# A change to a kernel

A Trainium2 kernel in raw Bass. Each change is traced through the code before it is run; then its result is given, and at the end why.

## The inputs

From the reference program:

~~~python
D_MODEL = 1024
BATCH = 1
SEQ = 256
DEPTH = 2
ROPE_THETA = 10000.0
NORM_EPS = 1e-6
NEG_INF = -1e30
TINY = 1e-30
D_FF = 2816
Q_BLOCK = 128
MLA_HEADS = 8
MLA_NOPE = 64
MLA_ROPE = 32
MLA_V = 64
MLA_Q_LORA = 256
MLA_KV_LORA = 128
GLA_HEADS = 4
GLA_DK = 64
GLA_DV = 128
GLA_GATE_RANK = 16
GLA_GATE_TAU = 16.0
GLA_CHUNK = 64
NSA_HEADS = 16
NSA_KV_GROUPS = 4
NSA_HEAD_DIM = 64
NSA_CMP_LEN = 32
NSA_CMP_STRIDE = 16
NSA_CMP_HIDDEN = 128
NSA_SEL_LEN = 64
NSA_TOP_N = 16
NSA_WINDOW = 512
NSA_Q_BLOCK = 64
NSA_FORCE_SCORE = 1e4
HY_SPLITS = (MLA_Q_LORA, MLA_KV_LORA, MLA_ROPE, GLA_HEADS * GLA_DK, GLA_HEADS * GLA_DK,
             GLA_HEADS * GLA_DV, GLA_GATE_RANK, GLA_HEADS * GLA_DV)
HY_IN = sum(HY_SPLITS)
HY_OUT = MLA_HEADS * MLA_V + GLA_HEADS * GLA_DV
NSA_KV_WIDTH = NSA_KV_GROUPS * NSA_HEAD_DIM
NSA_SPLITS = (NSA_HEADS * NSA_HEAD_DIM,) + (NSA_KV_WIDTH,) * 6 + (NSA_HEADS * 3,)
NSA_IN = sum(NSA_SPLITS)
NSA_OUT = NSA_HEADS * NSA_HEAD_DIM
H_NA = 4
def setup_inputs(seed=0):
    out = dict(first_inputs(seed))
    for name, value in second_inputs(seed + 1).items():
        if name != "x":
            out[name + "_2"] = value
    return out
def setup_inputs(seed=0):
    import zlib
    import numpy as np
    out = dict(_drawn_inputs(seed))
    spreads = {}
    factors = {'mla_q_norm': 8.0,
     'mla_kv_norm': 5.238,
     'gla_out_norm': 5.513,
     'nsa_pos_k': 8.0,
     'q_norm_g_2': 5.713,
     'k_norm_g_2': 5.696,
     'norm2_g_2': 3.517,
     'conv_b_2': 5.088,
     'rpb_2': 4.168}
    for name, (base, spread) in spreads.items():
        noise = np.random.default_rng([zlib.crc32(name.encode()), seed]).standard_normal(out[name].shape)
        drawn = base * np.exp(spread * noise) if base else spread * noise
        out[name] = jnp.asarray(drawn.astype(out[name].dtype))
    for name, factor in factors.items():
        out[name] = (out[name] * factor).astype(out[name].dtype)
    return out
~~~

## The kernel

This version passes the check below. Parts that the changes do not touch are left out, as marked.

~~~python
from contextlib import ExitStack
import numpy as np
import concourse.bass as bass
from concourse import mybir
F32 = mybir.dt.float32
F32R = mybir.dt.float32r
BF16 = mybir.dt.bfloat16
I32 = mybir.dt.int32
ALU = mybir.AluOpType
ACT = mybir.ActivationFunctionType
X_AXIS = mybir.AxisListType.X
P = 128
S = 256
NT = S // P
D = 1024
KD = D // P
D_FF = 2816
STEPS = D_FF // 256
EPS = 1e-6
# ... lines 20 to 25 left out
NSPLIT = 3
# ... lines 27 to 30 left out
MLA_H, MLA_NOPE, MLA_ROPE, MLA_QK = 8, 64, 32, 96
# ... lines 32 to 35 left out
NS_IN = sum(NS_W.values())
# ... lines 37 to 52 left out
NSA_BLOCKS = [256] * 6 + [48] + [256] * 4
GLA_KV_BANKS = (4, 5, 2)
UQ_BANKS = ((0, 1), (3, 6))
G_BLOCK = 6
SEC_BLOCKS = [256] * 10
FFN_UNITS = 3 * STEPS
FFN_NORM = [0, 2, 3, 5, 7, 9]
N_PAR = 26
OUT_UNITS = 4
_at, U = 0, {}
# ... lines 63 to 66 left out
    U[_name] = _at
    _at += _n
N_UNITS = _at
TURN = {n: q for q, n in enumerate(["n0", "n1", "m0", "n2", "n3", "n4", "m1", "n5",
# ... lines 71 to 76 left out
for _s in FT_GROUPS:
    FT_G0[_s], FT_A0[_s], FT_D0[_s] = (sum(n[m] for m in FT_GROUPS if list(FT_GROUPS).index(m) < list(FT_GROUPS).index(_s))
                                       for n in (FT_GROUPS, FT_A, FT_D))
PROJ0 = {"hy": 0, "nsa": 8, "sec0": 19, "sec1": 29}
def out_tile(m, place):
    return (place + 4) % KD if m == 0 else place if m == 1 else KD - 1 - place
# ... lines 83 to 88 stand in the diff
                  ("cosax", 64), ("sinax", 64), ("ones", 128)]:
# ... lines 90 to 96 stand in the diff
        lo, hi = C[name]
        c[:, lo:hi] = np.asarray(a, np.float32).reshape(P, hi - lo)
    p = np.arange(P)
    put("ident", np.eye(P))
    put("ones", np.ones((P, P)))
# ... lines 102 to 132 left out
def build(nc, stream, consts, gains, conv, x, positions, pos_rows, cmp_w1, cmp_w2, final_gain, gla_gain,
          gla_a2, gla_ba, q_gain2, k_gain2, rpb2, out):
    ctx = ExitStack()
    with ctx:
        def sb(name, shape, dt=F32):
            return ctx.enter_context(nc.sbuf_tensor(name, shape, dt))
        def sem(name):
            return ctx.enter_context(nc.semaphore(name))
        bank = [ctx.enter_context(nc.psum_tensor(f"bank{i}", [P, 512], F32)) for i in range(8)]
# ... lines 142 to 144 left out
        X = sb("X", [P, NT, D])
        xt_hi = sb("xt_hi", [P, KD, S], F32R)
        xt_lo = sb("xt_lo", [P, KD, S], F32R)
        proj = sb("proj", [P, NT, NS_IN])
        work = sb("work", [P, 2 * 2048])
        QT = sb("QT", [P, 16 * S])
        KT = sb("KT", [P, 12 * S])
        O = sb("O", [P, NT, D])
# ... lines 153 to 156 left out
        gcol = sb("gcol", [P, N_GAIN])
# ... lines 158 to 173 left out
        rsin = sb("rsin", [P, 3, 48])
        rcos = sb("rcos", [P, 3, 48])
        neg_half = sb("neg_half", [P, 56])
# ... lines 177 to 182 stand in the diff
        o_ms = sb("o_ms", [P, NT])
        o_rstd = sb("o_rstd", [P, 3, NT])
        gate = sb("gate", [P, NT, 48])
        small = sb("small", [P, 4, 32])
# ... lines 187 to 197 stand in the diff
        unit_used = sem("unit_used")
        x_in = [sem(f"x_in{t}") for t in range(NT)]
        cst_in, gain_in, par_in = sem("cst_in"), sem("gain_in"), sem("par_in")
# ... lines 201 to 210 stand in the diff
        s_done, nm_done, exp_done, t_done = sem("s_done"), sem("nm_done"), sem("exp_done"), sem("t_done")
        pt_evac, pv_done = sem("pt_evac"), sem("pv_done")
        p_scaled = sem("p_scaled")
        o_copied, o_sum = sem("o_copied"), sem("o_sum")
        dve_own, act_own, pool_own = sem("dve_own"), sem("act_own"), sem("pool_own")
        const_ready, rope_arg, rope_tab = sem("const_ready"), sem("rope_arg"), sem("rope_tab")
        mla_sq, mla_ms, mla_rs, mla_cn, mla_tp, mla_ch, mla_cl, mla_q, mla_kv, mla_up = (
            sem("mla_" + n) for n in ("sq", "ms", "rs", "cn", "tp", "ch", "cl", "q", "kv", "up"))
        g_tp, g_ev, g_evd, g_z, g_ln, g_la, g_b, g_bt, g_d, g_e, g_qk, g_a, g_am, g_kt, g_kd, g_kv, g_st, g_o, \
            g_ms, g_rs, g_sr, g_ot, g_sq = (sem("g_" + n) for n in (
                "tp", "ev", "evd", "z", "ln", "la", "b", "bt", "d", "e", "qk", "a", "am", "kt", "kd", "kv", "st",
                "o", "ms", "rs", "sr", "ot", "sq"))
        c_w, c_dup, c_tp, c_m, c_h, c_b, c_hid, c_kc, c_kr, c_kt, c_kcT, c_s, c_sc, c_e, c_p, c_pt, c_pe, \
            c_gate, c_gt = (sem("c_" + n) for n in (
                "w", "dup", "tp", "m", "h", "b", "hid", "kc", "kr", "kt", "kcT", "s", "sc", "e", "p", "pt", "pe",
                "gate", "gt"))
        b_in = sem("b_in")
        e_sq, e_ms, e_rs, e_m, e_mr = (sem("e_" + n) for n in ("sq", "ms", "rs", "m", "mr"))
        o_part, o_added = sem("o_part"), sem("o_added")
        f_in = sem("f_in")
        stored = sem("stored")
        block = ctx.enter_context(nc.Block())
        def ffn_unit(f, kind, s):
            u0 = U[f"ffn{f}"]
            if kind == "d":
                return u0 + (FFN_UNITS - 1 if s == STEPS - 1 else 3 * s + 4)
            g = u0 if s == 0 else u0 + 3 * s - 1
            return g if kind == "g" else g + 1
        def ffn_steps(eng, f, triple):
            triple(f, 0, None)
            triple(f, 1, None)
            with eng.Fori(0, 4) as i:
                triple(f, 2, i)
                triple(f, 3, i)
# ... lines 245 to 250 stand in the diff
        LOW, HIGH, BOTH = slice(0, 64), slice(64, 128), slice(0, MLA_QK)
        heads = {}
        heads["mla"] = [dict(q=h, k=8 + h, rows=BOTH, causal=True,
                             v=lambda kt, h=h: work[:, 2048 + kt * 1024 + h * 128 + 64:2048 + kt * 1024 + h * 128 + 128])
# ... lines 255 to 305 left out
        def nsa_keys(ps, g):
            lo, hi = 8 + 4 * (g - 4), 9 + 4 * (g - 4)
# ... lines 308 to 397 left out
        def _(sp):
# ... lines 399 to 415 left out
            for l in range(2):
                for j, row in enumerate((q_gain2[l, 1, :], k_gain2[l, 1, :], q_gain2[l, 0, :], k_gain2[l, 0, :])):
                    for rows in (LOW, HIGH):
                        sp.dma_start(gain_col[rows, j, l:l + 1], row.unsqueeze(1)).then_inc(par_in, 16)
# ... lines 420 to 427 left out
            sp.wait_ge(x_upd, 4 * 11)
            sp.dma_start(out[0].rearrange("(t p) d -> p t d", p=P), X[:, :, :]).then_inc(stored, 16)
            sp.wait_ge(stored, 16)
# ... lines 431 to 445 stand in the diff
                for t in range(NT):
                    dst = out_bank[:, t * 256:t * 256 + width]
                    for k in range(KD):
# ... lines 449 to 451 left out
                        cols = slice(k * 256, k * 256 + width)
# ... lines 453 to 455 left out
                ins.then_inc(unit_used, 1)
            def gates(u, dst):
                pe.wait_ge(lo_done, u + 1)
                sl = u % NSPLIT
                for k in range(KD):
                    cols = slice(k * 256, k * 256 + 48)
# ... lines 462 to 478 left out
            def mix_out(m):
                u0 = U[f"mix{m}"]
                turn = TURN[f"m{m}"]
                for c in range(OUT_UNITS):
# ... lines 483 to 488 left out
                    for j, t, half in order:
# ... lines 490 to 493 left out
                        cols = slice(j * D + half * 512, j * D + half * 512 + 512)
# ... lines 495 to 501 left out
            def ffn_gu(f, kind, s, i):
# ... lines 503 to 506 left out
                turn = TURN[f"n{FFN_NORM[f]}"]
                for j in range(2):
                    for k in range(KD):
                        if s == 0 and kind == "g" and j == 0:
                            pe.wait_ge(xtl, 8 * turn + k + 1)
                        cols = slice(k * 256 + j * P, k * 256 + (j + 1) * P)
# ... lines 513 to 517 left out
            def ffn_down(f, s, i):
# ... lines 519 to 521 left out
                pe.wait_ge(hl_done, on(f * STEPS + s + 1, 2, i))
# ... lines 523 to 525 left out
                for j, t, half in order:
                    tok = slice(j * S + t * P, j * S + (t + 1) * P)
                    cols = slice(j * D + half * 512, j * D + half * 512 + 512)
# ... lines 529 to 534 left out
                ins.then_inc(unit_used, 1)
            def triple(f, s, i):
                if s >= 2:
# ... lines 538 to 543 stand in the diff
                ffn_steps(pe, f, triple)
                ffn_down(f, STEPS - 1, None)
            def feature_major(stage, lo=0, hi=None):
                a0, d0 = FT_A0[stage], FT_D0[stage]
                for g, (srcs, rows, _) in list(enumerate(ft_groups(stage)))[lo:hi]:
# ... lines 549 to 618 left out
            def sec_mixer(l):
                stage = f"sec{l}"
                u0, p0, j0, turn = U[f"sec_in{l}"], PROJ0[stage], JOB0[stage], TURN[f"n{6 + 2 * l}"]
# ... lines 622 to 1030 left out
        def _(act):
            own = [0]
            def link(ins):
                own[0] += 1
                ins.then_inc(act_own, 1)
                act.wait_ge(act_own, own[0])
            def split(u, i=None):
                if u >= N_UNITS:
                    return
                sl = u % NSPLIT
                act.wait_ge(raw_in[sl], on(16 * (u // NRAW + 1), 32, i))
# ... lines 1042 to 1068 stand in the diff
                        before(c)
                    split(u0 + c + NSPLIT)
                    act.wait_ge(unit_used, u0 + c + 1)
# ... lines 1072 to 1080 stand in the diff
                stage = f"sec{l}"
                u0, p0, j0 = U[f"sec_in{l}"], PROJ0[stage], JOB0[stage]
                jobs, g0 = heads[stage], FT_G0[stage]
# ... lines 1084 to 1091 stand in the diff
                    if n:
                        act.wait_ge(e_ms, 3 * l + n)
                    for t in range(NT):
                        act.activation(work[:, t * m * 64:(t + 1) * m * 64], proj[:, t, col:col + m * 64],
                                       ACT.Square).then_inc(e_sq, 1)
                def tiles(g):
                    act.wait_ge(ft_ps, g0 + g + 1)
# ... lines 1099 to 1108 left out
                def exponentials(m):
                    for i in (2 * m, 2 * m + 1):
# ... lines 1111 to 1113 left out
                        for qt in range(NT):
                            act.activation(p_of(i, qt, 0, S), bank[SEC_S[i % 2]][:, qt * S:(qt + 1) * S], ACT.Exp,
                                           bias=negmax[:, i % 4, qt:qt + 1],
                                           accum_out=sums[:, i % 4, qt:qt + 1]).then_inc(exp_done, 1)
# ... lines 1118 to 1204 left out
            def mix_out(m):
                for c in range(OUT_UNITS - 2):
                    split(U[f"mix{m}"] + c + NSPLIT)
            def triple(f, s, i):
                par = s % 2
                split(ffn_unit(f, "g", s) + NSPLIT, i)
# ... lines 1211 to 1225 stand in the diff
                act.wait_ge(mul_done, on(f * STEPS + s + 1, 2, i))
                act.activation(h_hi[:, par, :], h_f, ACT.Copy).then_inc(hh_done, 1)
                if last:
                    split(ffn_unit(f, "u", s) + NSPLIT)
# ... lines 1230 to 1233 left out
            def feature_major(stage, lo=0, hi=None):
                g0 = FT_G0[stage]
                for g, (srcs, rows, dst) in list(enumerate(ft_groups(stage)))[lo:hi]:
                    if g % 2:
                        continue
                    act.wait_ge(ft_ps, g0 + g + 1)
# ... lines 1240 to 1251 left out
            def attention(stage):
                jobs, j0 = heads[stage], JOB0[stage]
                def exponentials(i):
# ... lines 1255 to 1258 left out
                    for qt in range(NT):
                        n = ncols(job, qt)
                        act.activation(p_of(i, qt, 0, n), bank[S_BANKS[i % 4]][:, qt * S:qt * S + n], ACT.Exp,
                                       bias=negmax[:, i % 4, qt:qt + 1],
                                       accum_out=sums[:, i % 4, qt:qt + 1]).then_inc(exp_done, 1)
# ... lines 1264 to 1277 left out
            def hybrid_step(c):
                if c == 3:
# ... lines 1280 to 1285 left out
                    for n, (col, w) in enumerate(((HY_CQ, 256), (HY_CKV, 128))):
                        for t in range(NT):
                            act.activation(prob[:, 0:w], proj[:, t, col:col + w], ACT.Square,
                                           accum_out=ss[:, 8 + 2 * n + t:9 + 2 * n + t]).then_inc(mla_sq, 1)
# ... lines 1290 to 1295 left out
                if c == 5:
                    act.wait_ge(g_b, 1)
                    act.activation(gla_b, bank[6][:, :], ACT.Copy, scale=1.0 / 16.0).then_inc(g_bt, 1)
                    for k in range(3):
                        act.wait_ge(mla_tp, 1 if k < 2 else 2)
                        src = bank[4][:, k * S:(k + 1) * S] if k < 2 else bank[5][:, 0:S]
                        act.activation(ct_hi[:, k, :], src, ACT.Copy, scale=gcol[:, G_Q + k:G_Q + k + 1]).then_inc(mla_ch, 1)
# ... lines 1303 to 1306 left out
                    act.activation(gla_ed, gla_d, ACT.Exp, scale=-1.0).then_inc(g_e, 1)
                if c == 6:
                    act.wait_ge(g_kt, 1)
                    act.activation(gla_kdt, bank[6][:, :], ACT.Copy).then_inc(g_kd, 1)
            def nsa_step(c):
                if c == 5:
                    for m, b in enumerate((4, 5)):
                        act.wait_ge(c_b, m + 1)
                        dst = hid[m].rearrange("p (g n) -> p g n", g=4)[:, :, 0:NCMP]
                        src = bank[b][:, 0:60].rearrange("p (g n) -> p g n", g=4)
# ... lines 1317 to 1324 stand in the diff
            def nsa_exp(c):
                if c == 9:
                    act.wait_ge(c_sc, 1)
                    act.activation(pc, sc, ACT.Exp).then_inc(c_e, 1)
            def pair_out(stage, pair):
                if pair is None:
                    return
# ... lines 1332 to 1340 stand in the diff
            act.activation(rsin[:, :, :], red[:, :, :], ACT.Sin).then_inc(rope_tab, 1)
            act.activation(rcos[:, :, :], tmp48[:, :, :], ACT.Sin).then_inc(rope_tab, 1)
            norm(1)
            project("hy", U["hy_in"], HY_BLOCKS, hybrid_step)
            act.wait_ge(pj_evac, 8)
            act.wait_ge(g_kd, 1)
            act.activation(gla_sr.rearrange("p (t n) -> p t n", t=2), proj[:, :, HY_GR:HY_GR + 512],
                           ACT.Silu).then_inc(g_sr, 1)
            act.wait_ge(unit_used, U["uq"] + 1)
            for t in range(NT):
                for c0, n in ((0, 512), (512, 256)):
                    act.activation(prob[:, t * 768 + c0:t * 768 + c0 + n], bank[UQ_BANKS[t][c0 // 512]][:, 0:n], ACT.Copy,
                                   scale=float(MLA_QK) ** -0.5).then_inc(mla_q, 1)
# ... lines 1354 to 1363 left out
            for t in range(NT):
                for half in range(2):
                    act.activation(work[:, 2048 + t * 1024 + half * 512:2048 + t * 1024 + half * 512 + 512],
                                   bank[2 * t + half][:, :], ACT.Copy).then_inc(mla_kv, 1)
            for k in range(4):
                act.wait_ge(g_ot, k // 2 + 1)
                act.activation(xt_hi[:, k, :], bank[4 + k // 2][:, (k % 2) * S:(k % 2 + 1) * S],
                               ACT.Copy).then_inc(xth, 1)
# ... lines 1372 to 1376 left out
            norm(3)
            ffn(2)
            norm(4)
            project("nsa", U["nsa_in"], NSA_BLOCKS, nsa_step, nsa_exp)
            attention("nsa")
# ... lines 1382 to 1388 stand in the diff
                norm(7 + 2 * l)
                ffn(4 + l)
        @block.vector
        def _(dve):
            own = [0]
            def link(ins):
                own[0] += 1
                ins.then_inc(dve_own, 1)
                dve.wait_ge(dve_own, own[0])
            def split(u, i=None):
                if u >= N_UNITS:
                    return
                sl = u % NSPLIT
                dve.wait_ge(hi_done, on(u + 1, 6, i))
                dve.tensor_tensor(w_lo[:, sl, :], raw[:, sl, :], w_hi[:, sl, :].bitcast(F32),
# ... lines 1404 to 1437 stand in the diff
                        before(c)
                    split(u0 + c + NSPLIT)
                    if after:
                        after(c)
            def sec_mixer(l):
                stage = f"sec{l}"
                u0, j0 = U[f"sec_in{l}"], JOB0[stage]
                jobs, g0 = heads[stage], FT_G0[stage]
                groups = ft_groups(stage)
                def head_sums(n):
# ... lines 1448 to 1451 left out
                    dve.tensor_scalar(head_rms(ms, n), head_rms(ss, n), 1.0 / 64, EPS, ALU.mult,
                                      ALU.add).then_inc(e_ms, 1)
# ... lines 1454 to 1467 left out
                def scale(m):
# ... lines 1469 to 1481 left out
                def out_lo(place):
# ... lines 1483 to 1486 left out
                    hi = xt_hi[:, place, :].bitcast(F32)
# ... lines 1488 to 1555 left out
                split(u0 + 14)
            def update_x(scale, first_bank, turn, last_unit):
                scale = scale if isinstance(scale, list) else [scale] * NT
# ... lines 1559 to 1566 stand in the diff
                    dst = X[:, t, half * 512:(half + 1) * 512]
                    dve.scalar_tensor_tensor(dst, bank[first_bank + j][:, :], scale[t], dst, ALU.mult,
                                             ALU.add).then_inc(x_upd, 1)
            def mix_out(m):
                u0 = U[f"mix{m}"]
# ... lines 1572 to 1592 stand in the diff
                    ins.then_inc(cv_done, 1)
                dve.wait_ge(actg_done, on(f * STEPS + s + 1, 2, i))
                dve.wait_ge(unit_used, on(ffn_unit(f, "u", s) + 1, 6, i))
                if f or s:
                    dve.wait_ge(hl_done, on(f * STEPS + s, 2, i))
                dve.tensor_tensor(h_f, act_g[:, par, :], bank[2 * par + 1][:, :], ALU.mult).then_inc(mul_done, 1)
                dve.wait_ge(hh_done, on(f * STEPS + s + 1, 2, i))
                dve.tensor_tensor(h_lo[:, par, :], h_f, h_hi[:, par, :].bitcast(F32), ALU.subtract).then_inc(hl_done, 1)
                if last:
                    split(ffn_unit(f, "u", s) + NSPLIT)
                if s and not last:
# ... lines 1604 to 1610 stand in the diff
                    if g % 2 == 0:
                        continue
                    dve.wait_ge(ft_ps, g0 + g + 1)
                    if stage == "nsa" and g == 5:
# ... lines 1615 to 1620 left out
            def attention(stage):
# ... lines 1622 to 1631 left out
                def lo_part(pair):
                    if pair is None:
                        return
                    place = pair + (4 if stage == "mla" else 0)
# ... lines 1636 to 1638 left out
                def scale(i):
# ... lines 1640 to 1755 left out
            def nsa_rotate(c):
                b = c - 1 if c < 7 else c
                if b in (2, 3, 4, 5, 7, 8):
                    dve.wait_ge(pj_evac, PROJ0["nsa"] + b + 1)
                    at = sum(NSA_BLOCKS[:b])
# ... lines 1761 to 1764 left out
            def compressed_scores():
                dve.wait_ge(c_s, 2)
                s4 = sc.rearrange("p (t h n) -> p t h n", t=2, n=32)
                add = const("cmp_add").rearrange("p (t n) -> p t n", t=2)
# ... lines 1769 to 1775 left out
            def compressed_probabilities():
# ... lines 1777 to 1782 left out
                dve.tensor_reduce(small[:, 2, :], pc.rearrange("p (h n) -> p h n", n=32), X_AXIS,
                                  ALU.add).then_inc(c_p, 1)
# ... lines 1785 to 1787 left out
                dve.wait_ge(c_gate, 1)
# ... lines 1789 to 1794 left out
                dve.tensor_tensor(pc3, pc3, small[:, 1, :].unsqueeze(2).to_broadcast([P, 32, 32]),
                                  ALU.mult).then_inc(c_p, 1)
            dve.wait_ge(cst_in, 16)
            dve.tensor_copy(ident_b[:, :], ident)
# ... lines 1799 to 1807 stand in the diff
            for rows in (slice(0, 16), slice(64, 80)):
                link(dve.memset(gain_col[rows, 0:2, :], 1.0))
            link(dve.tensor_copy(pos_f[:, :], pos_i[:, :]))
            fr = const("freq")
# ... lines 1812 to 1869 left out
            for k in range(4):
                dve.wait_ge(xth, 8 * TURN["m0"] + 2 * (k // 2) + 2)
                dve.tensor_tensor(xt_lo[:, k, :], bank[4 + k // 2][:, (k % 2) * S:(k % 2 + 1) * S],
                                  xt_hi[:, k, :].bitcast(F32), ALU.subtract).then_inc(xtl, 1)
# ... lines 1874 to 1878 left out
            norm(3)
            ffn(2)
            norm(4)
            project(U["nsa_in"], NSA_BLOCKS, nsa_rotate, nsa_step)
            attention("nsa")
# ... lines 1884 to 1897 stand in the diff
                dve.wait_ge(e_mr, 3 * l + 3)
                update_x([o_rstd[:, 2, t:t + 1] for t in range(NT)], 0, (6, 8)[l], U[f"mix{2 + l}"] + OUT_UNITS - 1)
                norm(7 + 2 * l)
                ffn(4 + l)
        @block.gpsimd
        def _(pool):
            own = [0]
            def link(ins):
                own[0] += 1
                ins.then_inc(pool_own, 1)
                pool.wait_ge(pool_own, own[0])
# ... lines 1909 to 1917 stand in the diff
                        for h in range(4):
                            at = rpb2[l, h, 7 - (2 * qt + r2), 15:16]
                            src = bass.AP(tensor=at.tensor, offset=at.offset - (GRID - 1), ap=[[1, 64], [31, 4], [1, 64]])
                            pool.dma_start(na_bias[64 * r2:64 * r2 + 64, qt, h, :], src).then_inc(b_in, 16)
            link(pool.memset(neg_half[:, :], -0.5))
            norm(0)
            norm(1)
            pool.wait_ge(pj_evac, 3)
# ... lines 1926 to 1930 left out
            inv_sqrt(8, 4).then_inc(mla_rs, 1)
            pool.wait_ge(g_ms, 1)
            inv_sqrt(16, 8).then_inc(g_rs, 1)
# ... lines 1934 to 1949 left out
            for b in (2, 3, 4, 5, 7, 8):
                pool.wait_ge(pj_evac, p0 + b + 1)
                at = sum(NSA_BLOCKS[:b])
# ... lines 1953 to 1975 left out
def _stream(a):
# ... lines 1977 to 1992 left out
    def reorder(w, widths, order):
        at = dict(zip(widths, np.cumsum([0] + list(widths.values()))))
# ... lines 1995 to 2010 left out
def _lay_out(a):
    def cols(v):
        return np.ascontiguousarray(v.reshape(-1, P).T)
# ... lines 2014 to 2020 stand in the diff
    places[:, 0], places[:, 1] = pos[:P], pos[P:]
    for g in range(NS_GR):
# ... lines 2023 to 2043 left out
~~~

## The check

Each version is built for the chip and then run in the instruction-level simulator with its race detector on. The run must end, and the outputs must be finite and agree with the reference within bounds. A version can fail by a data race, a semaphore race, a deadlock, NaN or inf, wrong values, a read of memory that it has not written, or a refusal by the build. The simulator fills memory that was never written with NaN and refuses most reads of bytes that still belong to an earlier tile.

## Change 1, to the kernel above

~~~diff
--- before.py
+++ after.py
@@ -83,6 +83,11 @@
 NORM_STAGE = ["ffn0", "hy_in", "ffn1", "ffn2", "nsa_in", "ffn3", "sec_in0", "ffn4", "sec_in1", "ffn5"]
 def rms_turn(n):
     return n + (1 if n >= 6 else 0)
+def x_turn(n):
+    return n if n <= 6 else n + 1
+def xt_bank(n, k):
+    return (2 if n in (1, 3, 4, 6, 8) else 4) + k // 2
+FFN_OF_NORM = {0: 0, 2: 1, 3: 2, 5: 3, 7: 4, 9: 5}
 _c, C = 0, {}
 for _name, _n in [("ident", 128), ("flip", 128), ("block_tri", 128), ("causal", 128), ("dil", 2 * 256), ("na_mask", 64),
                   ("cmp_add", 64), ("cmp_01", 64), ("freq", 48), ("cos1", 16), ("sin1", 16),
@@ -90,7 +95,7 @@
     C[_name] = (_c, _c + _n)
     _c += _n
 N_CONST = _c
-G_NORM, G_OUT, G_Q, G_KV, N_GAIN = 0, 80, 96, 98, 99
+G_NORM, G_OUT, G_Q, G_KV, G_FINAL, N_GAIN = 0, 80, 96, 98, 99, 107
 def shape_constants():
     c = np.zeros((P, N_CONST), np.float32)
     def put(name, a):
@@ -177,6 +182,11 @@
         ss = sb("ss", [P, 56])
         ms = sb("ms", [P, 56])
         rstd = sb("rstd", [P, 56])
+        x_rstd = sb("x_rstd", [P, 11, NT])
+        half_rstd = sb("half_rstd", [P, 4, NT])
+        rstd_diag = sb("rstd_diag", [P, NT, P])
+        rstd_row = sb("rstd_row", [P, S])
+        fg_col = sb("fg_col", [P, KD])
         negmax = sb("negmax", [P, 4, 2])
         sums = sb("sums", [P, 4, 2])
         rsum = sb("rsum", [P, 4, 2])
@@ -187,11 +197,12 @@
         def const(name):
             return cst[:, C[name][0]:C[name][1]]
         ident = const("ident")
-        xn = work[:, 0:2048].rearrange("p (t d) -> p t d", t=NT)
+        squared = work[:, 0:2048].rearrange("p (t d) -> p t d", t=NT)
         na_bias = work[:, 2048:4096].rearrange("p (t h s) -> p t h s", t=NT, h=4)
         act_g = QT[:, 0:1024].rearrange("p (b n) -> p b n", b=2)
         h_f = QT[:, 1024:1536]
         conv_y = QT[:, 1536:2560].rearrange("p (b n) -> p b n", b=2)
+        g_scaled = QT[:, 2560:3584].rearrange("p (b n) -> p b n", b=2)
         qk = QT[:, :].rearrange("p (h s) -> p h s", s=S)
         raw_in = [sem(f"raw_in{i}") for i in range(NRAW)]
         hi_done, lo_done = sem("hi_done"), sem("lo_done")
@@ -201,10 +212,11 @@
         x_upd = sem("x_upd")
         x_part = sem("x_part")
         sq_done, ms_done, rstd_done = sem("sq_done"), sem("ms_done"), sem("rstd_done")
-        xn0, xn1 = sem("xn0"), sem("xn1")
+        diag_done, row_ps, gs_done = sem("diag_done"), sem("row_ps"), sem("gs_done")
         xt_ps, xth, xtl = sem("xt_ps"), sem("xth"), sem("xtl")
         actg_done, mul_done, hh_done, hl_done = sem("actg_done"), sem("mul_done"), sem("hh_done"), sem("hl_done")
         cv_mid, cv_left, cv_done = sem("cv_mid"), sem("cv_left"), sem("cv_done")
+        fg_done = sem("fg_done")
         pj_evac = sem("pj_evac")
         ft_ready_d, ft_ready_p = sem("ft_ready_d"), sem("ft_ready_p")
         ft_ps, ft_a, ft_d = sem("ft_ps"), sem("ft_a"), sem("ft_d")
@@ -245,6 +257,8 @@
             triple(f, 10, None)
         def on(n, per, i):
             return n if i is None else i * per + n
+        def norm_gain(n, k):
+            return fg_col[:, k:k + 1] if n == 6 else gcol[:, G_NORM + 8 * n + k:G_NORM + 8 * n + k + 1]
         def tap(l, n, s, j, i):
             c = on(2 * s + j, 4, i)
             return ccol[:, l, n, c:c + 1] if i is None else ccol[:, l, n, bass.ds(c, 1)]
@@ -431,15 +445,22 @@
         @block.tensor
         def _(pe):
             def norm(n):
-                pe.wait_ge(xn0, n + 1)
+                r = x_turn(n)
                 for t in range(NT):
                     for k in range(KD):
-                        if t == 1 and k % 4 == 0:
-                            pe.wait_ge(xn1, 2 * n + k // 4 + 1)
+                        if k % 4 == 0 and r:
+                            pe.wait_ge(x_upd, 4 * r - 3 + 2 * t + k // 4)
+                        elif k == 0:
+                            pe.wait_ge(x_in[t], 16)
                         at = ((k % 2) * 2 + t) * P
-                        ins = pe.transpose(bank[4 + k // 2][:, at:at + P], xn[:, t, k * P:(k + 1) * P], ident)
+                        ins = pe.transpose(bank[xt_bank(n, k)][:, at:at + P], X[:, t, k * P:(k + 1) * P], ident)
                         if t == 1 and k % 2:
                             ins.then_inc(xt_ps, 1)
+            def row_of_rstd(f):
+                pe.wait_ge(diag_done, f + 1)
+                for t in range(NT):
+                    ins = pe.matmul(bank[7][:, t * P:(t + 1) * P], const("ones"), rstd_diag[:, t, :], start=True, stop=True)
+                ins.then_inc(row_ps, 1)
             def token_major(u, name, width, out_bank, first_turn):
                 pe.wait_ge(lo_done, u + 1)
                 sl = u % 3
@@ -538,6 +559,8 @@
                     pe.wait_ge(mul_done, on(f * STEPS + s - 1, 2, i))
                 ffn_gu(f, "g", s, i)
                 ffn_gu(f, "u", s, i)
+                if s == 0:
+                    row_of_rstd(f)
                 if s:
                     ffn_down(f, s - 1, i)
             def ffn(f):
@@ -1042,27 +1065,37 @@
                 if u >= NSPLIT:
                     act.wait_ge(unit_used, on(u - NSPLIT + 1, 6, i))
                 act.activation(w_hi[:, sl, :], raw[:, sl, :], ACT.Copy).then_inc(hi_done, 1)
-            def squares(r):
-                for q in range(4):
-                    t, half = q // 2, slice(q % 2 * 512, q % 2 * 512 + 512)
+            def squares(r, t):
+                for q in (2 * t, 2 * t + 1):
+                    half = slice(q % 2 * 512, q % 2 * 512 + 512)
                     if r:
                         act.wait_ge(x_upd, 4 * r - 3 + q)
                     else:
                         act.wait_ge(x_in[t], 16)
-                    act.activation(xn[:, t, half], X[:, t, half], ACT.Square, accum_out=ss[:, q:q + 1]).then_inc(sq_done, 1)
-            def norm(n, between=None):
-                r = rms_turn(n)
-                squares(r)
-                if between:
-                    between()
+                    act.activation(squared[:, t, half], X[:, t, half], ACT.Square,
+                                   accum_out=ss[:, q:q + 1]).then_inc(sq_done, 1)
+            def norm(n):
+                r, u = x_turn(n), U[NORM_STAGE[n]]
+                if n:
+                    split(u + 1)
+                else:
+                    act.wait_ge(gain_in, 16)
+                squares(r, 0)
+                if n == 6:
+                    act.wait_ge(fg_done, 1)
                 for k in range(KD):
                     act.wait_ge(xt_ps, 4 * n + k // 2 + 1)
-                    g = G_NORM + 8 * n + k
-                    act.activation(xt_hi[:, k, :], bank[4 + k // 2][:, (k % 2) * S:(k % 2 + 1) * S], ACT.Copy,
-                                   scale=gcol[:, g:g + 1]).then_inc(xth, 1)
-                if n:
-                    for ahead in (2, 1):
-                        split(U[NORM_STAGE[n]] + NSPLIT - ahead)
+                    act.activation(xt_hi[:, k, :], bank[xt_bank(n, k)][:, (k % 2) * S:(k % 2 + 1) * S], ACT.Copy,
+                                   scale=norm_gain(n, k)).then_inc(xth, 1)
+                if n == 0:
+                    split(0)
+                squares(r, 1)
+                if n == 6:
+                    squares(7, 0)
+                    squares(7, 1)
+                if n == 0:
+                    split(1)
+                split(u + 2)
             def project(stage, u0, blocks, after=None, before=None):
                 for c, width in enumerate(blocks):
                     if before:
@@ -1072,9 +1105,13 @@
                     if stage == "nsa" and c == G_BLOCK:
                         act.activation(gate_t, bank[c % 4][0:48, 0:S], ACT.Copy).then_inc(pj_evac, 1)
                         continue
-                    src = bank[c % 4][:, :].rearrange("p (t n) -> p t n", t=2)
-                    at = sum(blocks[:c])
-                    act.activation(proj[:, :, at:at + width], src[:, :, 0:width], ACT.Copy).then_inc(pj_evac, 1)
+                    r, at = {"hy": 1, "nsa": 4}[stage], sum(blocks[:c])
+                    if c == 0:
+                        act.wait_ge(rstd_done, r + 1)
+                    for t in range(NT):
+                        ins = act.activation(proj[:, t, at:at + width], bank[c % 4][:, t * 256:t * 256 + width], ACT.Copy,
+                                             scale=x_rstd[:, r, t:t + 1])
+                    ins.then_inc(pj_evac, 1)
                     if after:
                         after(c)
             def sec_mixer(l):
@@ -1084,8 +1121,13 @@
                 groups = ft_groups(stage)
                 def evac(c):
                     act.wait_ge(unit_used, u0 + c + 1)
-                    act.activation(proj[:, :, c * 256:(c + 1) * 256], bank[c % 2][:, :].rearrange("p (t n) -> p t n", t=2),
-                                   ACT.Copy).then_inc(pj_evac, 1)
+                    r = rms_turn(6 + 2 * l)
+                    if c == 0:
+                        act.wait_ge(rstd_done, r + 1)
+                    for t in range(NT):
+                        ins = act.activation(proj[:, t, c * 256:(c + 1) * 256], bank[c % 2][:, t * 256:(t + 1) * 256],
+                                             ACT.Copy, scale=x_rstd[:, r, t:t + 1])
+                    ins.then_inc(pj_evac, 1)
                 def head_squares(n):
                     col, m, _, last, _ = SEC_KINDS[n]
                     act.wait_ge(pj_evac, p0 + last + 1)
@@ -1211,15 +1253,15 @@
                 last = s == STEPS - 1
                 if not last:
                     split(ffn_unit(f, "u", s) + NSPLIT, i)
-                act.wait_ge(unit_used, on(ffn_unit(f, "u", s) + 1, 6, i))
+                act.wait_ge(gs_done, on(f * STEPS + s + 1, 2, i))
                 if s >= 2:
                     act.wait_ge(mul_done, on(f * STEPS + s - 1, 2, i))
                 if f < 4:
-                    act.activation(act_g[:, par, :], bank[2 * par][:, :], ACT.Silu).then_inc(actg_done, 1)
+                    act.activation(act_g[:, par, :], g_scaled[:, par, :], ACT.Silu).then_inc(actg_done, 1)
                 else:
                     l = f - 4
                     for j in range(2):
-                        act.activation(conv_y[:, par, j * S:(j + 1) * S], bank[2 * par][:, j * S:(j + 1) * S],
+                        act.activation(conv_y[:, par, j * S:(j + 1) * S], g_scaled[:, par, j * S:(j + 1) * S],
                                        ACT.Identity, scale=tap(l, 1, s, j, i), bias=tap(l, 3, s, j, i)).then_inc(cv_mid, 1)
                     act.wait_ge(cv_done, on(l * STEPS + s + 1, 2, i))
                     act.activation(act_g[:, par, :], conv_y[:, par, :], ACT.Gelu).then_inc(actg_done, 1)
@@ -1317,8 +1359,10 @@
                         act.activation(dst, src, ACT.Silu, bias=small[:, 0, m:m + 1]).then_inc(c_hid, 1)
                 if c == 7:
                     act.wait_ge(c_gt, 1)
-                    act.activation(gate[:, :, :], bank[G_BLOCK % 4][:, S:S + 96].rearrange("p (t n) -> p t n", t=NT),
-                                   ACT.Sigmoid).then_inc(c_gate, 1)
+                    for t in range(NT):
+                        ins = act.activation(gate[:, t, :], bank[G_BLOCK % 4][:, S + t * 48:S + (t + 1) * 48],
+                                             ACT.Sigmoid, scale=x_rstd[:, 4, t:t + 1])
+                    ins.then_inc(c_gate, 1)
                     feature_major("nsa", 0, 4)
                 if c == 9:
                     feature_major("nsa", 4)
@@ -1332,9 +1376,7 @@
                 act.wait_ge(pv_done, JOB0[stage] + (pair + 1) * JOBS_PER_PAIR[stage])
                 act.activation(xt_hi[:, pair + (4 if stage == "mla" else 0), :], bank[4 + pair % 2][:, 0:S],
                                ACT.Copy).then_inc(xth, 1)
-            norm(0, lambda: (split(0), act.wait_ge(gain_in, 16)))
-            for u in range(1, NSPLIT):
-                split(u)
+            norm(0)
             ffn(0)
             act.wait_ge(par_in, 16 * N_PAR)
             act.wait_ge(rope_arg, 1)
@@ -1382,7 +1424,6 @@
             mix_out(1)
             norm(5)
             ffn(3)
-            squares(6)
             for l in range(2):
                 norm(6 + 2 * l)
                 sec_mixer(l)
@@ -1404,34 +1445,43 @@
                                   ALU.subtract).then_inc(lo_done, 1)
             def mean_squares(lo, n, scale):
                 return dve.tensor_scalar(ms[:, lo:lo + n], ss[:, lo:lo + n], scale, EPS, ALU.mult, ALU.add)
-            def mean(r, t):
-                dve.wait_ge(sq_done, 4 * r + 2 * t + 1)
-                link(dve.tensor_scalar(ms[:, t:t + 1], ss[:, 2 * t:2 * t + 1], 1.0 / D, EPS, ALU.mult, ALU.add))
-                dve.wait_ge(sq_done, 4 * r + 2 * t + 2)
-                dve.scalar_tensor_tensor(ms[:, t:t + 1], ss[:, 2 * t + 1:2 * t + 2], 1.0 / D, ms[:, t:t + 1], ALU.mult,
+            def mean(r):
+                dve.wait_ge(sq_done, 4 * r + 4)
+                link(dve.tensor_scalar(ms[:, 0:NT], ss[:, 0:4:2], 1.0 / D, EPS, ALU.mult, ALU.add))
+                dve.scalar_tensor_tensor(ms[:, 0:NT], ss[:, 1:4:2], 1.0 / D, ms[:, 0:NT], ALU.mult,
                                          ALU.add).then_inc(ms_done, 1)
-            def norm(n, between=None):
-                r = rms_turn(n)
-                if n in (0, 6):
-                    mean(r, 0)
-                dve.wait_ge(rstd_done, 2 * r + 1)
-                dve.tensor_scalar(xn[:, 0, :], X[:, 0, :], rstd[:, 0:1], None, ALU.mult).then_inc(xn0, 1)
-                mean(r, 1)
-                dve.wait_ge(rstd_done, 2 * r + 2)
-                for half in (slice(0, 512), slice(512, D)):
-                    dve.tensor_scalar(xn[:, 1, half], X[:, 1, half], rstd[:, 1:2], None, ALU.mult).then_inc(xn1, 1)
-                if between:
-                    between()
-                q, g0 = TURN[f"n{n}"], G_NORM + 8 * n
+            def final_norm():
+                mean(6)
+                dve.wait_ge(rstd_done, 7)
+                dve.wait_ge(f_in, 16)
+                dve.wait_ge(xt_ps, 4 * 7)
+                for t in range(NT):
+                    dve.scalar_tensor_tensor(X[:, t, :], X[:, t, :], x_rstd[:, 6, t:t + 1], O[:, 0, :], ALU.mult,
+                                             ALU.mult).then_inc(x_upd, 2)
+            def norm(n):
+                r, u = rms_turn(n), U[NORM_STAGE[n]]
+                q = TURN[f"n{n}"]
                 for k in range(KD):
-                    dve.wait_ge(xth, 8 * q + 2 * (k // 2) + 2)
-                    src = bank[4 + k // 2][:, (k % 2) * S:(k % 2 + 1) * S]
+                    dve.wait_ge(xth, 8 * q + k + 1)
+                    src = bank[xt_bank(n, k)][:, (k % 2) * S:(k % 2 + 1) * S]
                     hi = xt_hi[:, k, :].bitcast(F32)
-                    dve.scalar_tensor_tensor(xt_lo[:, k, :], src, gcol[:, g0 + k:g0 + k + 1], hi,
+                    dve.scalar_tensor_tensor(xt_lo[:, k, :], src, norm_gain(n, k), hi,
                                              ALU.mult, ALU.subtract).then_inc(xtl, 1)
-                if n:
-                    for ahead in (2, 1):
-                        split(U[NORM_STAGE[n]] + NSPLIT - ahead)
+                if n == 0:
+                    split(0)
+                split(u + 1)
+                if n == 6:
+                    final_norm()
+                split(u + 2)
+                mean(r)
+                if n in FFN_OF_NORM:
+                    f = FFN_OF_NORM[n]
+                    dve.wait_ge(rstd_done, r + 1)
+                    for t in range(NT):
+                        ins = dve.tensor_scalar(rstd_diag[:, t, :], ident, x_rstd[:, r, t:t + 1], None, ALU.mult)
+                    ins.then_inc(diag_done, 1)
+                    if f < 4:
+                        dve.tensor_scalar(half_rstd[:, f, :], x_rstd[:, r, :], 0.5, None, ALU.mult)
             def project(u0, blocks, after=None, before=None):
                 for c in range(len(blocks)):
                     if before:
@@ -1559,8 +1609,6 @@
                 for j in range(4):
                     t, half = j // 2, j % 2
                     if j in (0, 2):
-                        if j == 2 and turn < 9:
-                            mean(turn + (1 if turn < 6 else 2), 0)
                         dve.wait_ge(x_part, 2 * turn + 1 + j // 2)
                     if j == 3:
                         dve.wait_ge(unit_used, last_unit + 1)
@@ -1572,21 +1620,33 @@
                 for c in range(OUT_UNITS - 2):
                     split(u0 + c + NSPLIT)
                 update_x(1.0, 0, (1, 4, 6, 8)[m], u0 + OUT_UNITS - 1)
+            def scaled_gate(f, s, i):
+                par = s % 2
+                dve.wait_ge(unit_used, on(ffn_unit(f, "g", s) + 1, 6, i))
+                dve.tensor_tensor(g_scaled[:, par, :].rearrange("p (j n) -> p j n", j=2),
+                                  bank[2 * par][:, :].rearrange("p (j n) -> p j n", j=2),
+                                  rstd_row[:, :].unsqueeze(1).to_broadcast([P, 2, S]), ALU.mult).then_inc(gs_done, 1)
             def triple(f, s, i):
                 par = s % 2
+                if s:
+                    scaled_gate(f, s, i)
                 split(ffn_unit(f, "g", s) + NSPLIT, i)
                 last = s == STEPS - 1
                 if not last:
                     split(ffn_unit(f, "u", s) + NSPLIT, i)
+                if s == 0:
+                    dve.wait_ge(row_ps, f + 1)
+                    link(dve.tensor_copy(rstd_row[:, :], bank[7][:, 0:S]))
+                    scaled_gate(f, s, i)
                 if f >= 4:
                     l = f - 4
                     for j in range(2):
-                        y, g = conv_y[:, par, j * S:(j + 1) * S], bank[2 * par][:, j * S:(j + 1) * S]
+                        y, g = conv_y[:, par, j * S:(j + 1) * S], g_scaled[:, par, j * S:(j + 1) * S]
                         dve.wait_ge(cv_mid, on(2 * (l * STEPS + s) + 2, 4, i))
                         dve.scalar_tensor_tensor(y[:, 1:S], g[:, 0:S - 1], tap(l, 0, s, j, i), y[:, 1:S], ALU.mult,
                                                  ALU.add).then_inc(cv_left, 1)
                     for j in range(2):
-                        y, g = conv_y[:, par, j * S:(j + 1) * S], bank[2 * par][:, j * S:(j + 1) * S]
+                        y, g = conv_y[:, par, j * S:(j + 1) * S], g_scaled[:, par, j * S:(j + 1) * S]
                         dve.wait_ge(cv_left, on(2 * (l * STEPS + s) + j + 1, 4, i))
                         ins = dve.scalar_tensor_tensor(y[:, 0:S - 1], g[:, 1:S], tap(l, 2, s, j, i), y[:, 0:S - 1],
                                                        ALU.mult, ALU.add)
@@ -1604,7 +1664,8 @@
                     split(ffn_unit(f, "d", s - 1) + NSPLIT, i)
             def ffn(f):
                 ffn_steps(dve, f, triple)
-                update_x(0.5 if f < 4 else 1.0, 4, (0, 2, 3, 5, 7, 9)[f], ffn_unit(f, "d", STEPS - 1))
+                scale = [half_rstd[:, f, t:t + 1] if f < 4 else x_rstd[:, (8, 10)[f - 4], t:t + 1] for t in range(NT)]
+                update_x(scale, 4, (0, 2, 3, 5, 7, 9)[f], ffn_unit(f, "d", STEPS - 1))
             def feature_major(stage, lo=0, hi=None):
                 g0 = FT_G0[stage]
                 for g, (srcs, rows, dst) in list(enumerate(ft_groups(stage)))[lo:hi]:
@@ -1799,9 +1860,10 @@
             dve.tensor_copy(flip_b[:, :], const("flip"))
             dve.tensor_copy(na_mask_b[:, :], const("na_mask"))
             dve.tensor_copy(causal_b[:, :], const("causal")).then_inc(const_ready, 1)
-            norm(0, lambda: split(0))
-            for u in range(1, NSPLIT):
-                split(u)
+            dve.wait_ge(gain_in, 16)
+            dve.tensor_tensor(fg_col[:, :], gcol[:, G_NORM + 48:G_NORM + 56], gcol[:, G_FINAL:G_FINAL + KD],
+                              ALU.mult).then_inc(fg_done, 1)
+            norm(0)
             dve.wait_ge(par_in, 16 * N_PAR)
             link(dve.tensor_scalar(head_gain[:, :, 0:3, :], head_gain[:, :, 0:3, :], 0.125, None, ALU.mult))
             link(dve.tensor_scalar(gain_col[:, 0:3:2, :], gain_col[:, 0:3:2, :], 0.125, None, ALU.mult))
@@ -1884,14 +1946,6 @@
             mix_out(1)
             norm(5)
             ffn(3)
-            dve.wait_ge(f_in, 16)
-            frow = O[:, 0, :]
-            for t in range(NT):
-                if t == 1:
-                    mean(6, 1)
-                dve.wait_ge(rstd_done, 2 * 6 + t + 1)
-                dve.scalar_tensor_tensor(X[:, t, :], X[:, t, :], rstd[:, t:t + 1], frow, ALU.mult,
-                                         ALU.mult).then_inc(x_upd, 2)
             for l in range(2):
                 norm(6 + 2 * l)
                 sec_mixer(l)
@@ -1909,9 +1963,12 @@
             def inv_sqrt(lo, n):
                 return pool.tensor_tensor(rstd[:, lo:lo + n], ms[:, lo:lo + n], neg_half[:, lo:lo + n], ALU.pow)
             def norm(r):
-                for t in range(NT):
-                    pool.wait_ge(ms_done, 2 * r + t + 1)
-                    inv_sqrt(t, 1).then_inc(rstd_done, 1)
+                pool.wait_ge(ms_done, r + 1)
+                root = pool.tensor_tensor(x_rstd[:, r, :], ms[:, 0:NT], neg_half[:, 0:NT], ALU.pow)
+                if r == 7:
+                    link(root)
+                    root = pool.tensor_tensor(x_rstd[:, r, :], x_rstd[:, r, :], x_rstd[:, 6, :], ALU.mult)
+                root.then_inc(rstd_done, 1)
             def fetch_bias(l):
                 for r2 in range(2):
                     for qt in range(NT):
@@ -2014,7 +2071,7 @@
     norms = [a["ffn_norm"][0, 0], a["mix_norm"][0], a["ffn_norm"][0, 1], a["ffn_norm"][1, 0], a["mix_norm"][1],
              a["ffn_norm"][1, 1], a["norm1_g_2"][0], a["norm2_g_2"][0], a["norm1_g_2"][1], a["norm2_g_2"][1]]
     gains = np.concatenate([cols(np.stack(norms)), cols(a["out_norm_g_2"]), cols(a["mla_q_norm"]),
-                            cols(a["mla_kv_norm"])], 1)
+                            cols(a["mla_kv_norm"]), cols(a["final_norm"])], 1)
     conv = np.concatenate([a["conv_w_2"], a["conv_b_2"][:, None]], 1).reshape(2, 4, D_FF // P, P).transpose(3, 0, 1, 2)
     pos = a["positions"][0]
     places = np.zeros((P, 3), pos.dtype)
~~~

### Trace

1. Hunks in order.
- `x_turn`, `xt_bank`, `FFN_OF_NORM` are new. `G_FINAL` = 99 and `N_GAIN` = 107.
- New SBUF: `x_rstd`, `half_rstd`, `rstd_diag`, `rstd_row`, `fg_col`. `xn` becomes `squared`, and `g_scaled` is QT 2560..3584.
- Semaphores: `xn0`/`xn1` give way to `diag_done`, `row_ps`, `gs_done`; `fg_done` is added.
- PE: transposes read raw X into banks 2-5 or 4-7; `row_of_rstd` writes bank 7.
- ACT: `squares` is split by t, splits are reordered, evacuations scale by `x_rstd`, and Silu and conv read `g_scaled`.
- DVE: one `mean` per norm, `final_norm` inside norm 6, diag, half scale and `scaled_gate`; the `xth` wait threshold changes.
- Pool: one `rstd_done` per norm, and r = 7 multiplies by r = 6. Host: the final gain is added to `gains`.

2. Is the algebra right? The FFN gate gets rstd per token through `rstd_row`; u stays raw, so h·Wd lacks one factor of rstd. `update_x` supplies it as `half_rstd` or `x_rstd[:, 8 or 10]`, and `rms_turn(7)` = 8, `rms_turn(9)` = 10. The projections scale by r = 1, 4, 7, 9, and the gate Sigmoid by index 4. Norm 6 transposes X before the final norm, with gain norm1·final and scale x_rstd7·x_rstd6. The values agree.

3. Counts of `x_upd`. After ffn3 it is 24. PE norm 6 waits 4·6-3+2t+k//4 = 21..24. `final_norm` adds 2 per t: 26, 28. `squares(7,·)` waits 25, 26, 27, 28. Norm 7 has r = 8 and waits 29..32 after mix2. The end is 44 = 4·11, as SP expects.

4. Can `final_norm` overwrite X too soon? It waits for `sq_done` 28 inside `mean(6)`, `rstd_done` 7 and `xt_ps` 28. Both readers of X, the ACT squares and the PE transposes, are covered. `squares(7)` rewrites `ss` only after `x_upd`, which follows `mean(6)`.

5. Could norm 6 lock up? ACT: split(u+1), squares 6 t0, copies, squares 6 t1, squares 7, split(u+2). DVE: lo parts, split(u+1), `final_norm`, split(u+2), `mean(7)`. Each wait points to an earlier item on the other engine. For norm 0, ACT runs split 0, 1, 2 around `squares`, and DVE runs 0, 1, 2 in the same order. For n > 0, split(u) was already issued by the last FFN triple (`u`+3 = u0+33) where an FFN precedes. No cycle.

6. FFN, s = 0. PE does g, u, then waits `diag_done` f+1, set in DVE `norm` before `ffn`. DVE splits units 3 and 4, which need `unit_used` 1 and 2 through ACT; both precede the row matmul. Bank 7 is then copied under `link`, and `ffn_down(0)` waits `hl_done`, later on DVE. At s = 1, g is unit 2, already split. In the loop, s = 2, i = 0 gives `gs_done` 11f+3; s = 10 gives 11f+11. These match one increment per step.

7. Is `g_scaled` overwritten while ACT reads it? At step s DVE has passed `actg_done` for s-2 in its own earlier triple, and that increment follows ACT's reads. For conv, DVE rereads `g_scaled` only after `cv_mid`, and ACT had waited `gs_done`. Bank 2·par is reused under `mul_done` s-2, which follows the DVE read.

8. `half_rstd` carries no increment of its own and is read on DVE much later. `link(dve.tensor_copy(rstd_row...))` on the same FIFO engine stands between and waits for completion. `rstd_diag` t = 0 is covered by the t = 1 increment.

9. Banks at norm 1: `x_upd` ≥ 1 frees banks 2,3, since the multiply of step 9 precedes it on DVE. k = 4 waits `x_upd` ≥ 2, after DVE has read banks 4 and 5 in `update_x`. The remaining DVE reads are of 6 and 7. Disjoint.

10. Operands: `row_of_rstd` is fp32 ones by fp32 diag, [128,128] to 128 columns each, with nothing accumulating. The gate multiply has one PSUM and one SBUF input. `ss[:, 0:4:2]` takes columns 0, 2 and `ss[:, 1:4:2]` takes 1, 3, both [P,2]. New SBUF is about 2.2 KB per partition; the full total cannot be formed from the printed lines.

11. Removed waits: PE formerly reached `ident` through `xn0`, which followed DVE's `wait_ge(cst_in, 16)`. PE `norm(0)` now waits only `x_in[t]`. The start of the PE body is left out, so this stays open and carries no weight.

12. DVE in `norm`: before, `dve.wait_ge(xth, 8 * q + 2 * (k // 2) + 2)`; now `dve.wait_ge(xth, 8 * q + k + 1)`. Take n = 0 (q = 0), k = 0. ACT copies bank 4 columns 0..255, making `xth` 1, then goes straight on to k = 1, reading bank 4 columns 256..511. Its wait `xt_ps` ≥ 4n+k//2+1 = 1 already holds. DVE passes `xth` ≥ 1 and runs `scalar_tensor_tensor` on bank 4 columns 0..255, all 128 partitions. Nothing orders this with ACT's k = 1 copy.

13. Do two reads at disjoint columns matter? The Trainium skill's PSUM page says two engines on one bank × quadrant collide, ScalarE read with VectorE read included and at disjoint columns, with wrong data. The old threshold was 2 for k = 0 and k = 1, so ACT had left the bank. The unchanged GLA output code keeps `2 * (k // 2) + 2`, and the conv code waits for both `cv_mid` halves. The same gap repeats for k = 2, 4, 6 and in all ten norms. For odd k, ACT has moved to the next bank, so those are clean.

14. Weighing. The algebra, counts and FFN handshakes close. The unordered pair in step 12 is met in the first norm: ACT on k = 1 and DVE on k = 0 start off the same event. The forecast is a PSUM bank conflict between ScalarE and VectorE in bank 4, reported as a data race. What doubt remains is whether the detector counts read against read.

Verdict before the run: it fails with a data race (chance of passing: 36 in 100).

### Result

The version failed with a data race.

~~~text
PsumBankConflict: PSUM bank conflict (core 0): DVE READ(bank4) and the earlier Activation READ(bank4) both use PSUM bank 4, partitions 0-31, and nothing orders them: the earlier instruction is Activation instruction #4 and engine DVE is only synchronized with Activation instructions through #3.
Prior Instruction I-8009 : ACT Activation wait:S[xt_ps]>=1 out=[dt.float32r@xt_hi_set+256:[[2048, 128], [1, 256]]] in=[dt.float32@bank4_set+256:[[512, 128], [1, 256]], 0, dt.float32@gcol_set+1:[[107, 128], [1, 1]], 0] func=ActivationFunctionType.Copy  update:S[xth]++1
Current Instruction I-10076 : DVE TensorScalarPtr wait:S[xth]>=1 out=[dt.float32r@xt_lo_set:[[2048, 128], [1, 256]]] in=[dt.float32@bank4_set:[[512, 128], [1, 256]], dt.float32@gcol_set:[[107, 128], [1, 1]], dt.float32@xt_hi_set:[[2048, 128], [1, 256]]] op0=AluOpType.mult reverse0=False op1=AluOpType.subtract reverse1=False apply_transpose=False is_tensor_scalar_addr=False is_scalar_tensor_tensor=True is_tensor_tensor_scan=False negate_second_output=False  update:S[xtl]++1
~~~

## Trying a fix

Step 12 found it: ACT I-8009 is the k = 1 copy of bank 4 columns 256 to 511, Activation #4; DVE I-10076 is the k = 0 subtraction, held only by `xth` >= 1, hence synchronized through #3. Both halves' copies must precede it: restore `2 * (k // 2) + 2` in the shared `norm`, covering all ten norms.

~~~diff
--- before.py
+++ after.py
@@ -1463,5 +1463,5 @@
                 q = TURN[f"n{n}"]
                 for k in range(KD):
-                    dve.wait_ge(xth, 8 * q + k + 1)
+                    dve.wait_ge(xth, 8 * q + 2 * (k // 2) + 2)
                     src = bank[xt_bank(n, k)][:, (k % 2) * S:(k % 2 + 1) * S]
                     hi = xt_hi[:, k, :].bitcast(F32)
~~~

For each pair of k, DVE now starts only after both ACT copies from that bank, while ACT's next copies use another bank. ACT issues all eight copies without needing `xtl`, so the higher threshold adds no cycle, and its last value stays 8q + 8. The counts of steps 3 to 6 are untouched. The risk is a later fault that this early stop hid, in left-out lines, the `x_rstd` paths or values. Chance of passing: 77 in 100.

The patched version passed the check.

The run confirms that the restored threshold removes the conflict and that no later fault shows in the check; the patched version was not run on a chip. The patch cures the fault and adds no order beyond need: for odd k the two thresholds are equal, and only k = 0, 2, 4, 6 wait one copy longer. It gives up the overlap of DVE's even-k subtraction with ACT's odd-k copy in one bank; the rest of the change stays.

## Why change 1 failed

The rule is the one of the Trainium skill's PSUM page: two engines may not access one bank and 32-partition quadrant at the same time, two reads at disjoint columns included. Before the change, the threshold of 2 for both k = 0 and k = 1 kept DVE out until ACT had left the bank. A chip would be harmed when the two accesses overlap in time, mostly with wrong data; not run.

The trace in hindsight. The forecast of the trace was right, and steps 12 and 13 decided it. The recounted `x_upd` (24, 28, 44), `gs_done` (11f+3, 11f+11) and about 2.2 KB of new SBUF hold. Step 11 rested on left-out lines, the start of the PE body; the patched version still waits only for `x_in[t]` in PE `norm(0)`, so its pass settles that doubt for the check. The closing doubt, whether the detector counts read against read, is settled: the message reports READ against READ.

To carry over. When a semaphore threshold between two engines that access PSUM is lowered, check whether any access of the first engine that the new threshold no longer covers, read or write, uses the bank and quadrant that the second engine accesses, even at other columns.
